# A change to a kernel

A Trainium2 kernel in raw Bass. Each change is traced through the code before it is run; then its result is given, and at the end why.

## The inputs

From the reference program:

~~~python
D_MODEL = 1024
BATCH = 1
SEQ = 512
DEPTH = 1
HEAD_DIM = 64
MIX_WIDTH = D_MODEL
ATTN_WIDTH = MIX_WIDTH // 2
ATTN_Q_HEADS = ATTN_WIDTH // HEAD_DIM
ATTN_KV_HEADS = 2
KV_WIDTH = ATTN_KV_HEADS * HEAD_DIM
WINDOW = 128
ATTN_BLOCK = 128
RWKV_WIDTH = MIX_WIDTH // 4
RWKV_HEADS = RWKV_WIDTH // HEAD_DIM
DECAY_LORA = 64
ICLR_LORA = 64
RWKV_LN_EPS = 64e-5
GLA_VAL_WIDTH = MIX_WIDTH // 4
GLA_HEADS = 4
GLA_VAL_DIM = GLA_VAL_WIDTH // GLA_HEADS
GLA_KEY_WIDTH = GLA_VAL_WIDTH // 2
GLA_KEY_DIM = GLA_KEY_WIDTH // GLA_HEADS
GLA_GATE_LORA = 16
GLA_GATE_NORMALIZER = 16.0
GLA_CHUNK = 64
IN_SPLITS = (ATTN_WIDTH, KV_WIDTH, KV_WIDTH, ATTN_WIDTH,
             3 * RWKV_WIDTH, RWKV_WIDTH,
             GLA_KEY_WIDTH, GLA_KEY_WIDTH, GLA_VAL_WIDTH, GLA_VAL_WIDTH)
IN_WIDTH = 2 * ATTN_WIDTH + 2 * KV_WIDTH + 4 * RWKV_WIDTH + 2 * GLA_KEY_WIDTH + 2 * GLA_VAL_WIDTH
NORM_EPS = 1e-6
DEPTH_2 = 2
N_META = 16
BLOCK_Q = 128
ROPE_THETA = 10000.0
RMS_EPS = 1e-6
def setup_inputs(seed=0):
    out = dict(first_inputs(seed))
    for name, value in second_inputs(seed + 1).items():
        if name != "x":
            out[name + "_2"] = value
    return out
def setup_inputs(seed=0):
    import zlib
    import numpy as np
    out = dict(_drawn_inputs(seed))
    spreads = {}
    factors = {'attn_sinks': 4.357,
     'rwkv_mu_w': 8.0,
     'rwkv_a0': 4.001,
     'rwkv_k_k': 5.165,
     'rwkv_k_a': 2.887,
     'rwkv_ln_w': 3.394,
     'rwkv_ln_b': 4.687,
     'gla_gk_b': 3.448,
     'gla_norm_w': 3.373,
     'da_lambda_q1_2': 8.0,
     'da_subln_2': 3.265,
     'dsa_norm_2': 4.327,
     'dsa_idx_k_norm_2': 5.623,
     'ffn_norm_2': 2.877,
     'ffn_conv_b_2': 2.923}
    for name, (base, spread) in spreads.items():
        noise = np.random.default_rng([zlib.crc32(name.encode()), seed]).standard_normal(out[name].shape)
        drawn = base * np.exp(spread * noise) if base else spread * noise
        out[name] = __import__('jax').numpy.asarray(drawn.astype(out[name].dtype))
    for name, factor in factors.items():
        out[name] = (out[name] * factor).astype(out[name].dtype)
    return out
~~~

## The kernel

This version passes the check below. Parts that the changes do not touch are left out, as marked.

~~~python
import math
from contextlib import ExitStack
import numpy as np
from concourse import mybir
P = 128
D = 1024
KT = D // P
T1 = 512
META = 16
T2 = T1 + META
HALF = T2 // 2
KEEP = META - 4
TK = T2 - KEEP
HALF_K = TK // 2
# ... lines 15 to 17 left out
W_RING = 4
SPLIT = 2
BIG = 1e30
# ... lines 21 to 36 left out
N_OUT = 8
# ... lines 38 to 40 left out
N_DOWN = 3 * KT
# ... lines 42 to 45 left out
S_DA = S_OUT1 + N_OUT
# ... lines 47 to 49 left out
S_DSA = S_DOWN0 + N_DOWN
# ... lines 51 to 54 left out
def build(nc, ins, out_t):
# ... lines 56 to 75 left out
        def link(self, ins):
            self.did(ins)
            self.settle()
    psum = ctx.enter_context(nc.psum_tensor("banks", [P, 8, 512], F32))
# ... lines 80 to 82 left out
    ones = sb("ones", [P, P])
# ... lines 84 to 86 left out
    rs = sb("rs", [P, T2])
    ada = sb("ada", [P, 24])
    small = sb("small", [P, 64])
# ... lines 90 to 95 stand in the diff
    fold = sb("fold", [P, P])
    F32R = mybir.dt.float32r
# ... lines 98 to 101 left out
    hn_raw = first.enter_context(nc.sbuf_tensor("hn_raw", [P, KT * (T2 + 1)], F32))
    hn1 = hn_raw[:, 0:KT * T2].rearrange("p (k t) -> p k t", k=KT)
    h1 = hn_raw[:, 0:KT * (T1 + 1)].rearrange("p (k t) -> p k t", k=KT)
# ... lines 105 to 236 left out
    hn_hi = sb("hn_hi", [P, KT, T2], F32R)
    hn_lo = sb("hn_lo", [P, KT, T2], F32R)
# ... lines 239 to 305 left out
    hi_loaded = [sem(f"hi_loaded{r}") for r in range(W_RING)]
    lo_summed = [sem(f"lo_summed{r}") for r in range(W_RING)]
# ... lines 308 to 320 left out
    S = {n: sem(n) for n in names}
    block = ctx.enter_context(nc.Block())
    def bank(b, n=T1):
        return psum[:, b, 0:n]
    def pair(g, parts=P):
        return psum[0:parts, 2 * (g % 3):2 * (g % 3) + 2, 0:HALF]
    def halves(v):
        return v.rearrange("p (a b) -> p a b", a=2)
# ... lines 329 to 358 left out
    OUT_BANKS = (2, 6, 1, 5, 3, 7, 0, 4)
# ... lines 360 to 379 left out
    EPS = 1e-6
# ... lines 381 to 386 left out
    G_QI, G_Q, G_K, G_V = 1, 5, 13, 21
# ... lines 388 to 434 left out
    def split_at(n):
        r = w_turn(n)[0]
        return w_hi[:, r, :], w_lo[:, r, :]
    END = (slice(META, META + T1 // 2), slice(META + T1 // 2, T2))
    def tokens(v):
        return slice((0, KEEP, META)[max(0, v - 4)], T2)
    def square_sum(v):
        return prob1(0) if v == 2 else u_c[:, 0, :]
    def square(v, k):
        if k == 0:
            return square_sum(v)
        return prob1(1 + k % 2) if v == 2 else sq[:, k % 2, :]
    def tensor_block2(pe):
        mm = nc.tensor.matmul
        def slot(n):
            r, count = w_turn(n)
            pe.wait_ge(lo_summed[r], count)
            return [w.rearrange("p (k m) -> p k m", k=KT) for w in split_at(n)]
        ALL = ((0, HALF), (HALF, T2))
        KEPT = ((KEEP, KEEP + HALF_K), (KEEP + HALF_K, T2))
        OUTPUT = ((META, T2),)
        def both(g, w, x, j, k, first, last, parts=ALL):
            for a, (lo, hi) in enumerate(parts):
                o = psum[:, 2 * (g % 3) + a, 0:hi - lo]
                mm(o, w[0][:, j, :], x[0][:, k, lo:hi], start=first, stop=False)
                mm(o, w[0][:, j, :], x[1][:, k, lo:hi], start=False, stop=False)
                ins_ = mm(o, w[1][:, j, :], x[0][:, k, lo:hi], start=False, stop=last)
            return ins_
        def norm_sum(v, parts=ALL):
# ... lines 464 to 467 left out
        def project(s0, groups, v, free, after=None, parts=ALL, between=None, parts_of=None, pair_of=lambda g: g):
# ... lines 469 to 622 left out
        def da_output():
# ... lines 624 to 631 left out
            for k in range(KT):
                pe.wait_ge(S["o_split"], k + 1)
                for g in range(2):
                    last = both(g, w[g], (o_hi, o_lo), k, k, k == 0, k == KT - 1)
                    if k == KT - 1:
                        last.then_inc(S["slot_used"], 1)
                if k + 2 < KT:
                    output_transposes(k + 2)
        def residual(s0, base, first_free, parts=ALL, first=0):
            for g in range(first, KT):
# ... lines 642 to 650 left out
                last.then_inc(S["slot_used"], 1)
        def residual_read(g, base):
            pe.wait_ge(S["res_done"], base + (7, 8, 6)[g])
        def ffn(i, v, s_up, s_down, base, up_parts=ALL, down_parts=ALL):
# ... lines 655 to 661 left out
            for g in range(KT - i):
# ... lines 663 to 666 left out
                for part in range(3):
                    w = slot(n)
                    for k in range(8 * part, min(8 * part + 8, FT)):
                        if g == 0:
                            pe.wait_ge(S["a_ready"], FT * i + k + 1)
# ... lines 672 to 679 stand in the diff
            if g < 0:
                return
# ... lines 682 to 688 left out
        def first_da_scores(g, k):
# ... lines 690 to 692 left out
                pe.wait_ge(S["v_ch"], N_DA - 2 - 16)
                da_scores(0)
# ... lines 695 to 707 stand in the diff
        v_transpose(7, 0)
        pe.wait_ge(S["once_dve"], 3)
# ... lines 710 to 715 left out
        def dsa_free(g):
# ... lines 717 to 719 left out
            if g == 7:
                pe.wait_ge(S["once_dve"], 9)
            g -= 3
            if g < G_QI:
                pe.wait_ge(S["once_dve"], 4)
            elif g < G_Q:
                pe.wait_ge(S["rope_read"], 8 + (g - G_QI) // 2 + 1)
            elif g < G_V:
                pe.wait_ge(S["rope_read"], 10 + (g - G_Q) // 2 + 1)
            else:
                pe.wait_ge(S["v_ch"], 8 + g + (g == N_DSA - 4) - G_V + 1)
        def index_key_sums():
            pe.wait_ge(S["once_act"], 2)
            pe.wait_ge(S["norm_var"], 5)
            mm(psum[:, 6, 0:T1], ones[:, :], prob1(0)[:, KEYS], start=True, stop=True).then_inc(S["once_pe"], 1)
        def index_weights():
            pe.wait_ge(S["once_dve"], 2)
# ... lines 737 to 739 left out
            last.then_inc(S["once_pe"], 1)
        def index_weights_turned():
            pe.wait_ge(S["once_dve"], 6)
            for n, w in TILES[1:]:
                last = mm(psum[0:w, 3, 8 * (n - 1):8 * n], wch[:, n * P:n * P + w], col("fold8", 0, 8), start=True, stop=True)
            last.then_inc(S["once_pe"], 1)
        def index_key_folded():
            pe.wait_ge(S["once_dve"], 7)
            mm(psum[:, 7, 0:T1], fold[:, :], k_own, start=True, stop=True).then_inc(S["once_pe"], 1)
        def index_scores(g, k):
# ... lines 750 to 761 left out
            else:
                for b in range(2):
                    pe.wait_ge(scattered[b], 128 * 5)
                pe.wait_ge(S["once_dve"], 9)
# ... lines 766 to 770 left out
        def dsa_after(g):
            if g == 1:
# ... lines 773 to 779 stand in the diff
                v_transpose(g - G_V - 1, 8)
        def dsa_parts(g):
            return (KEYS_PART,) if g < G_QI else (LATER_PART,) if g < G_Q else ALL
        KEYS_PART, LATER_PART = (META, T2), (P, T2)
        project(S_DSA, range(N_DSA), 4, dsa_free, dsa_after, between=index_scores, parts_of=dsa_parts, pair_of=dsa_pair)
# ... lines 785 to 789 left out
            pe.wait_ge(S["a_max"], DA_N + 2 * len(DSA_UNITS))
            pe.wait_ge(S["a_pt"], DA_N + len(DSA_UNITS))
# ... lines 792 to 799 stand in the diff
            o = psum[:, 2 * ((KT - 1) % 3) + a, 0:T1 // 2]
            for k in range(FT):
                if a == 0 and k % 8 == 0:
                    w.append(slot(N_SLOTS - 3 + k // 8))
                mm(o, w[k // 8][0][:, k % 8, :], a_hi[:, k, END[a]], start=k == 0, stop=False)
                mm(o, w[k // 8][0][:, k % 8, :], a_lo[:, k, END[a]], start=False, stop=False)
                last = mm(o, w[k // 8][1][:, k % 8, :], a_hi[:, k, END[a]], start=False, stop=k == FT - 1)
                if a == 1 and k == 3:
                    last_sum(0)
            last.then_inc(S["slot_used"], 1)
        last_sum(1)
    def pool_block2(pool):
        g = nc.gpsimd
        def high_load(n):
            if n >= N_SLOTS:
                return
            if n >= S_DA + W_RING:
                pool.wait_ge(S["slot_used"], n - W_RING + 1)
            g.dma_start(split_at(n)[0], ins["weights"][n]).then_inc(hi_loaded[w_turn(n)[0]], 16)
        def low_sum(n):
            if n >= N_SLOTS:
# ... lines 821 to 826 stand in the diff
                g.tensor_tensor(o_lo[:, k, :], oT[:, k, :], o_hi[:, k, :].bitcast(F32), ALU.subtract).then_inc(S["o_split"], 1)
        def rope_sums(i):
            pool.wait_ge(S["rope_read"], i + 1)
            g.tensor_tensor(rope_t(i, 0), rope_t(i, 0), rope_t(i, 1), ALU.subtract)
            g.tensor_tensor(rope_t(i, 3), rope_t(i, 3), rope_t(i, 2), ALU.add).then_inc(S["rope_done"], 1)
# ... lines 832 to 839 stand in the diff
            if n == S_DSA + 6:
                pool.wait_ge(S["norm_var"], 5)
                g.memset(qlast, 0.0).then_inc(S["zeroed"], 1)
# ... lines 843 to 849 stand in the diff
        if n >= N_SLOTS:
            return
        if n < S_DA:
            act.wait_ge(S["slot_used"], n - SPLIT + 1 if n >= S_SPLIT + SPLIT else S_IN1)
            act.wait_ge(*ring_loaded(n))
            nc.scalar.activation(ring_hi(n), ring_slot(n), ACT.Copy).then_inc(S["w_hi_done"], 1)
            return
        r, count = w_turn(n)
        act.wait_ge(hi_loaded[r], count)
        if n < S_DA + W_RING:
            act.wait_ge(S["slot_used"], S_DA)
# ... lines 861 to 869 stand in the diff
        def ahead(n):
            weight_high(act, n + W_RING - 1)
        def norm_tile(v, k, gain):
            t = tokens(v)
            if v < 6:
                A(hn_hi[:, k, t], h[:, k, t], ACT.Identity, scale=gain(k)).then_inc(S["x_hi"], 1)
            if k >= 3:
# ... lines 877 to 889 stand in the diff
                    ahead(s0 + parts * g + part)
                act.wait_ge(S["res_done"], base + g + 1)
                norm_tile(v, g, gain)
        def scatter(i, p, dst):
            act.wait_ge(S["rope_done"], i + 1)
            for r in range(4):
                m = 4 * p + r
                for half, src in enumerate((rope_t(i, 0), rope_t(i, 3))):
                    at = 64 * (m % 2) + 32 * half
                    act.dma_start(dst(m)[at:at + 32], src[32 * r:32 * r + 32, :]).then_inc(scattered[i % 2], 16)
        def to_tokens(j):
            act.wait_ge(S["v_tr"], 8 + j + 1)
            A(vtok[:, 0:4, j * P:(j + 1) * P], psum[:, 6, :].rearrange("p (n m) -> p n m", n=4), ACT.Copy)
            A(vtok[0:16, 4, j * P:(j + 1) * P], psum[0:16, 7, 0:P], ACT.Copy).then_inc(S["v_tok"], 1)
        def output_high(j, base, func=ACT.Copy, **kw):
            act.wait_ge(S["hd_tr"], base + j + 1)
            A(o_hi[:, j, 0:4 * P], turned(j), func, **kw).then_inc(S["o_hi"], 1)
        def last_high(layer, func=ACT.Copy, **kw):
            act.wait_ge(S["o_last_tr"], layer + 1)
            A(o_hi[:, :, 4 * P:T2], turned_last(), func, **kw).then_inc(S["o_last_hi"], 1)
        def da_exps(v):
# ... lines 911 to 914 left out
            for c in range(2):
# ... lines 916 to 919 left out
                A(dst, src, ACT.Exp, bias=stat[:, v % 4, c:c + 1], scale=-1.0, accum_out=esum[:, 2 * v + c:2 * v + c + 1]).then_inc(S["a_exp"], 1)
        def da_attention():
# ... lines 922 to 931 left out
            def square(hd):
                item = DA_ITEMS.index(hd)
                act.wait_ge(S["a_o"], item + 1)
                if item:
                    act.wait_ge(S["hd_sum"], item)
                if hd is None:
                    A(osq[:, 4, :], otok[:, 4, 0:P], ACT.Square).then_inc(S["hd_sq"], 1)
                else:
                    A(osq[:, 0:4, :], otok[:, 0:4, hd * P:(hd + 1) * P], ACT.Square).then_inc(S["hd_sq"], 1)
            def root(batch, a, b):
                act.wait_ge(S["hd_var"], batch + 1)
                A(oroot[:, a:b], oroot[:, a:b], ACT.Sqrt).then_inc(S["hd_std"], 1)
# ... lines 944 to 967 left out
        def dsa_attention():
            def copy(v):
# ... lines 970 to 973 left out
                if p is None:
                    A(pt2[:, v % 2, 0, :], psum[:, 4, :], ACT.Copy)
                    A(pt2[0:16, v % 2, 1, 0:P], psum[0:16, 5, 0:P], ACT.Copy).then_inc(S["a_pt"], 1)
                else:
                    A(pt2[:, v % 2, :, 0:keys(n)], psum[:, 4:6, 0:keys(n)], ACT.Copy).then_inc(S["a_pt"], 1)
            def high(first, end):
                for p in range(first, end):
                    act.wait_ge(S["a_o"], outputs_done(max(DSA_UNITS.index((p, 3)), LAST_AT[1])))
                    A(o_hi[:, p, :], oT[:, p, :], ACT.Copy).then_inc(S["o_hi"], 1)
# ... lines 983 to 990 left out
        def ffn(i, v, s_up):
            t = tokens(v + 1)
            def product_high(m):
                act.wait_ge(S["prod_done"], FT * i + m + 1)
                A(a_hi[:, m, t], u_c[:, (2 * m + 1) % 4, t], ACT.Copy).then_inc(S["a_hi_done"], 1)
            for g in range(N_UP):
                ahead(s_up + g)
# ... lines 998 to 1002 left out
                elif g:
                    product_high(g // 2 - 1)
            product_high(FT - 1)
        act.wait_ge(S["meta_in"], 16)
# ... lines 1007 to 1019 stand in the diff
            ahead(S_DA + 2 * i + 1)
        scatter(7, 3, to_k)
        for g in range(16, N_DA):
# ... lines 1023 to 1025 left out
            ahead(S_DA + g)
# ... lines 1027 to 1032 left out
        ahead(S_DSA)
        act.wait_ge(S["slot_used"], S_DSA + 1)
        A(prob1(0)[:, KEYS], bank(0), ACT.Square).then_inc(S["once_act"], 1)
        norm_root(4)
        ahead(S_DSA + 1)
        act.wait_ge(S["once_dve"], 5)
        A(k_inv, k_inv, ACT.Sqrt).then_inc(S["once_act"], 1)
        for g in range(2, N_DSA):
# ... lines 1041 to 1044 left out
            for u in range(*IDX_AT.get(g + 1, (0, 0))):
                act.wait_ge(S["i_sc"], u + 1)
                for c in range(2):
                    if u >= 2:
                        act.wait_ge(S["i_acc"], 2 * (u - 2) + c + 1)
                    A(idx_relu(u, c), idx_bank(u, c), ACT.Relu, scale=0.125).then_inc(S["i_relu"], 1)
# ... lines 1051 to 1060 left out
        A(stat2[:, 6:7], ones[:, 0:1], ACT.Sqrt)
        residual(6, S_DOWN1, 3, 24, groups=KT - 1)
# ... lines 1063 to 1076 stand in the diff
    def vector_block2(ve, st):
        V = nc.vector
        def norm_tile(v, k, gain):
            t = tokens(v)
            if v < 6:
# ... lines 1082 to 1104 stand in the diff
        def tables_times(f):
            st.did(V.tensor_scalar(cosT, cosT, f, None, ALU.mult))
            st.link(V.tensor_scalar(sinT, sinT, f, None, ALU.mult))
        rs2 = halves(rs[:, :])
        cos2, sin2 = halves(cosT), halves(sinT)
        def rope(i, s0, g):
            ve.wait_ge(S["slot_used"], s0 + g + 2)
            if i >= 2:
                ve.wait_ge(scattered[i % 2], 128 * (i // 2))
            if i in (8, 9):
                a, b = (psum[:, 2 * (x % 3), 0:NL] for x in (g, g + 1))
                c, s = cosT[:, LATER], sinT[:, LATER]
                x0, x1, x2, x3 = whole = [rope_t(i, j)[:, LATER] for j in range(4)]
            else:
                a, b = pair(g), pair(g + 1)
                c, s = cos2, sin2
                whole = [rope_t(i, j) for j in range(4)]
                x0, x1, x2, x3 = (halves(x) for x in whole)
            V.tensor_tensor(x0, a, c, ALU.mult)
            V.tensor_tensor(x1, b, s, ALU.mult)
            V.tensor_tensor(x2, a, s, ALU.mult)
            V.tensor_tensor(x3, b, c, ALU.mult).then_inc(S["rope_read"], 1)
            if i >= 10:
                return
            ve.wait_ge(S["rope_read"], i + 1)
            V.tensor_tensor(whole[0], whole[0], whole[1], ALU.subtract)
            V.tensor_tensor(whole[3], whole[3], whole[2], ALU.add).then_inc(S["rope_done"], 1)
        def da_values():
# ... lines 1133 to 1136 left out
            for j in range(8):
# ... lines 1138 to 1142 left out
                ve.wait_ge(S["slot_used"], S_DA + 16 + j + 1)
                V.tensor_tensor(halves(vch[:, j % 2, :]), pair(16 + j), rs2, ALU.mult).then_inc(S["v_ch"], 1)
# ... lines 1145 to 1182 left out
        def da_attention():
# ... lines 1184 to 1206 left out
            def scale(hd):
# ... lines 1208 to 1245 left out
        def dsa_soft(v):
# ... lines 1247 to 1250 left out
            if p is None:
                V.tensor_tensor_reduce(out=halves(dsa_prob(v, 0)), in0=psum[:, 2 * (v % 2):2 * (v % 2) + 2, 0:HALF], in1=halves(sel[:, 3, :]),
                                       scale=-0.125, scalar=BIG, op0=ALU.add, op1=ALU.min, accum_out=stat[:, v % 4, 0:1]).then_inc(S["a_max"], 2)
            else:
                bias = sel[:, n - 1, 0:keys(n)] if n else causalf[:, :]
# ... lines 1256 to 1297 left out
        def residual(v, s0, parts, base, gain=None, groups=KT):
            for g in range(groups):
                ve.wait_ge(S["slot_used"], s0 + parts * (g + 1))
                x = h[:, g, tokens(v)]
                if v < 5:
                    V.tensor_tensor(halves(x), halves(x), pair(g), ALU.add).then_inc(S["res_done"], 1)
                elif v == 5:
                    V.tensor_tensor(halves(x), halves(x), kept_pair(g), ALU.add).then_inc(S["res_done"], 1)
# ... lines 1306 to 1308 left out
        def ffn(i, v, s_up, s_down, base, gain=None):
# ... lines 1310 to 1317 left out
            for g in range(N_UP):
                n = N_UP * i + g
                ve.wait_ge(S["slot_used"], s_up + g + 1)
                if i == 0:
                    V.tensor_tensor(halves(u_in[:, g % 4, 2:T2 + 2]), pair(g), rs2, ALU.mult).then_inc(S["u_evac"], 1)
                else:
                    V.tensor_tensor(halves(u_in[:, g % 4, KEEP + 2:T2 + 2]), kept_pair(g), halves(rs[:, KEEP:T2]), ALU.mult).then_inc(S["u_evac"], 1)
# ... lines 1325 to 1334 left out
                    V.tensor_tensor(c, u_c[:, (g - 1) % 4, t], c, ALU.mult).then_inc(S["prod_done"], 1)
                elif g:
# ... lines 1337 to 1345 stand in the diff
                st.did(V.scalar_tensor_tensor(out=y1(g), in0=y1(g), scalar=small[:, 16 + g:17 + g], in1=rs[:, 0:T1], op0=ALU.mult, op1=ALU.mult))
            if 0 < g <= KT:
# ... lines 1348 to 1351 left out
        ve.wait_ge(S["once_act"], 1)
        st.link(V.tensor_tensor(stat2[:, 4:5], stat2[:, 3:4], stat2[:, 2:3], ALU.subtract))
        st.did(V.tensor_scalar(stat2[:, 4:5], stat2[:, 4:5], -LAMBDA_INIT, None, ALU.add))
        st.link(V.tensor_scalar(stat2[:, 5:6], col("subln"), 1.0 - LAMBDA_INIT, None, ALU.mult))
        norm_scale(2)
        ve.wait_ge(S["rope_in"], 48)
        st.did(V.scalar_tensor_tensor(out=cosT, in0=cosT, scalar=-0.125, in1=rs[:, :], op0=ALU.mult, op1=ALU.mult))
        st.link(V.scalar_tensor_tensor(out=sinT, in0=sinT, scalar=-0.125, in1=rs[:, :], op0=ALU.mult, op1=ALU.mult))
        for i in range(8):
            if i == 4:
                tables_times(-8.0)
            rope(i, S_DA, 2 * i)
            if i == 0:
                V.tensor_tensor(wi_w, wi_w, col("dsa_norm", 0, 8).rearrange("p (k o) -> p k o", o=1).to_broadcast([P, KT, 32]), ALU.mult).then_inc(S["once_dve"], 1)
# ... lines 1366 to 1373 left out
        ve.wait_ge(S["slot_used"], S_DSA + 1)
        V.tensor_scalar(k_own, bank(0), col("idx_norm"), col("half_sign"), ALU.mult, ALU.mult).then_inc(S["once_dve"], 1)
        st.link(V.tensor_tensor(k_rs, rs[:, KEYS], rs[:, KEYS], ALU.mult))
        scale_tables()
        ve.wait_ge(S["once_pe"], 2)
        st.link(V.scalar_tensor_tensor(out=k_inv, in0=bank(6), scalar=1.0 / P, in1=k_rs, op0=ALU.mult, op1=ALU.mult))
        V.tensor_scalar(k_inv, k_inv, EPS, None, ALU.add).then_inc(S["once_dve"], 1)
        ve.wait_ge(S["once_act"], 3)
        st.link(V.reciprocal(k_inv, k_inv))
        st.did(V.tensor_tensor(k_rs[0:64], cosT[0:64, KEYS], k_inv[0:64], ALU.mult))
        st.link(V.tensor_tensor(k_rs[64:P], sinT[64:P, KEYS], k_inv[64:P], ALU.mult))
        ve.wait_ge(S["once_pe"], 3)
        V.tensor_tensor(wch[:, LATER], psum[:, 5, 0:NL], rs[:, LATER], ALU.mult).then_inc(S["once_dve"], 1)
# ... lines 1387 to 1399 stand in the diff
            x = sel[0:w, n - 1, META:keys(n)]
            for c in range(2):
# ... lines 1402 to 1444 left out
        for j in range(8):
            ve.wait_ge(S["slot_used"], S_DSA + G_V + j + 1)
            if j >= 2:
                ve.wait_ge(S["v_tr"], 8 + j - 1)
            V.tensor_tensor(halves(vch[:, j % 2, :]), pair(dsa_pair(G_V + j)), rs2, ALU.mult).then_inc(S["v_ch"], 1)
# ... lines 1450 to 1456 left out
        ffn(1, 5, S_UP1, S_DOWN1, 24)
        last = KT - 1
# ... lines 1459 to 1471 stand in the diff
        def final(a, tiles):
            ve.wait_ge(S["final_done"], a * (KT + 1) + 1)
            for k in tiles:
                if k < KT - 1:
                    ve.wait_ge(S["x_hi"], KT * 6 + k + 1)
                    V.tensor_tensor(h[:, k, END[a]], h[:, k, END[a]], rs[:, END[a]], ALU.mult).then_inc(S["final_done"], 1)
                else:
# ... lines 1479 to 1491 stand in the diff
    def _(sp):
# ... lines 1493 to 1499 left out
        def refill(n):
            if n < S_IN1 + RING1:
                sp.wait_ge(S["slot_used"], n - RING + 1)
            elif n < S_SPLIT + RING1:
                sp.wait_ge(S["slot_used"], n - RING1 + 1)
# ... lines 1505 to 1541 left out
        def store(a, k, end):
            sp.wait_ge(S["final_done"], (KT + 1) * a + 1 + end)
            sp.dma_start(out_t[:, k:end, END[a].start - META:END[a].stop - META], h[:, k:end, END[a]]).then_inc(S["out_stored"], 16)
# ... lines 1545 to 1549 left out
    def _(pe):
        mm = nc.tensor.matmul
        def slot(n):
            pe.wait_ge(*ring_loaded(n))
            return ring_slot(n).rearrange("p (k m) -> p k m", k=KT)
# ... lines 1555 to 1634 left out
        def s1_scores(u):
            n, g = units[u]
            lo = max(0, n - 1) * P
# ... lines 1638 to 1899 left out
        for g in range(N_OUT):
            w = split_slot(S_OUT1 + g)
            for j, k in enumerate(MIX_ORDER):
                if g == 0:
# ... lines 1904 to 1911 stand in the diff
        g = nc.gpsimd
        g.memset(zb[:, :, 0:1], 0.0).then_inc(S["zeroed"], 1)
# ... lines 1914 to 1923 left out
        pool.wait_ge(S["slot_used"], S_IN1 + N_IN1)
# ... lines 1925 to 1943 left out
    def _(act):
        A = nc.scalar.activation
# ... lines 1946 to 1958 stand in the diff
        for k in range(KT):
            act.wait_ge(S["hn_ready"], k + 1)
            A(h1_hi(k), h1[:, k, 1:T1 + 1], ACT.Copy).then_inc(S["x_hi"], 1)
        weight_high(act, S_SPLIT)
        weight_high(act, S_SPLIT + 1)
        def take(item):
            if item == 1:
                act.wait_ge(S["slot_used"], S_SPLIT)
            elif item < 8 and item != 0:
                act.wait_ge(S["slot_used"], S_IN1 + item)
            elif item == 0:
                act.wait_ge(S["lora_done"], 1)
            elif item < 13:
                act.wait_ge(S["lora_done"], 2 + item - 8)
            else:
                act.wait_ge(S["slot_used"], S_IN1 + item - 6 + 1)
            return in_bank(item)
        def evac(dst, item, func=ACT.Copy, part=slice(0, P), **kw):
            return A(dst, in_bank(item)[part], func, **kw)
        def ahead(g):
            act.wait_ge(S["slot_used"], S_IN1 + g + 1)
            weight_high(act, S_IN1 + g + SPLIT)
# ... lines 1981 to 1996 left out
        for j in range(2):
            take(8 + j)
            evac(sg[:, j, :], 8 + j, ACT.Sigmoid, bias=col("w0", j)).then_inc(done, 1)
        for j in range(2):
            take(10 + j)
            evac(asig[:, j, :], 10 + j, ACT.Sigmoid, bias=col("a0", j)).then_inc(done, 1)
        take(12)
        evac(gz, 12, ACT.Identity, bias=col("gk_b")).then_inc(done, 1)
        for j in range(4):
# ... lines 2006 to 2008 left out
            if j == 0:
                act.wait_ge(S["g_absz"], 1)
                st.link(A(norm_tmp[:, 0:T1], norm_tmp[:, 0:T1], ACT.Exp))
                A(norm_tmp[:, 0:T1], norm_tmp[:, 0:T1], ACT.Ln, bias=1.0).then_inc(S["g_ln"], 1)
        act.wait_ge(S["v1_trans"], 1)
        A(v1tok, psum[:, 7, 0:512].rearrange("p (a b) -> p a b", a=4), ACT.Copy).then_inc(S["v1_tok"], 1)
# ... lines 2015 to 2072 left out
        A(r_dec, sg, ACT.Copy, scale=-math.exp(-0.5)).then_inc(S["r_pointwise"], 1)
# ... lines 2074 to 2084 left out
        A(r_e[:, E_DEC], r_dec, ACT.Exp).then_inc(S["r_pointwise"], 1)
        for c in range(4):
            act.wait_ge(S["g_ops"], c + 1)
            A(g_o[:, 0:2, c * P:(c + 1) * P], psum[:, c % 2, 0:2 * P].rearrange("p (j t) -> p j t", j=2), ACT.Copy).then_inc(S["g_ost"], 1)
# ... lines 2089 to 2091 left out
        for j in range(2):
            act.wait_ge(S["g_ovar"], j + 1)
            A(g_cols[:, 8 * j:8 * j + 8], g_cols[:, 8 * j:8 * j + 8], ACT.Sqrt).then_inc(S["g_osq"], 1)
        def r_tokens(k):
            act.wait_ge(S["r_tokps"], k + 1)
            m = 2 * TURNS[k]
            A(r_tok[:, m:m + 2, :, :], psum[:, 4 * (k % 2) + 3, :].rearrange("p (u q m) -> p u q m", u=2, q=4), ACT.Copy).then_inc(S["r_toksb"], 1)
# ... lines 2099 to 2110 left out
        for i in range(2):
            act.wait_ge(S["r_wps"], 2 + 2 * i + 2)
            r_copy(r_wt, i, 1, scale=-1.0).then_inc(S["r_wsb"], 1)
            act.wait_ge(S["r_ups"], i + 1)
            r_copy(r_ub, i, 3).then_inc(S["r_usb"], 1)
        def out_high(k):
            A(mix_hi(k), mix[:, k, :], ACT.Copy).then_inc(S["x_hi"], 1)
        for i in range(2):
            act.wait_ge(S["r_yps"], i + 1)
            A(sg[:, i, :], r_bank(i, 2), ACT.Copy).then_inc(S["r_ysb"], 1)
# ... lines 2121 to 2128 left out
        for i in range(2):
            act.wait_ge(S["r_norm_dve"], i + 3)
            A(r_cols[:, 16 + 8 * i:24 + 8 * i], r_cols[:, 16 + 8 * i:24 + 8 * i], ACT.Sqrt).then_inc(S["r_norm_act"], 1)
# ... lines 2132 to 2137 left out
        for g in range(N_OUT):
            act.wait_ge(S["slot_used"], S_OUT1 + g + 1)
            if g + SPLIT < N_OUT:
                weight_high(act, S_OUT1 + g + SPLIT)
# ... lines 2142 to 2154 stand in the diff
    @block.vector
    def _(ve):
        V = nc.vector
# ... lines 2158 to 2168 stand in the diff
        ve.wait_ge(S["params_in"], 16)
        for q in range(4):
# ... lines 2171 to 2174 left out
            for j in range(2):
                V.tensor_scalar(h1[:, k + j, 1:T1 + 1], h1[:, k + j, 1:T1 + 1], small[:, 8 + k + j:9 + k + j], ada[:, 4 * q + j:4 * q + j + 1],
                                ALU.mult, ALU.add).then_inc(S["hn_ready"], 1)
            if q:
                ve.wait_ge(S["hn_ready"], k)
                for j in (k - 2, k - 1):
                    V.tensor_tensor(zb_d(j), h1[:, j, 0:T1], h1[:, j, 1:T1 + 1], ALU.subtract).then_inc(S["shift_diff"], 1)
        ve.wait_ge(S["hn_ready"], KT)
        for k in range(KT - 2, KT):
            V.tensor_tensor(zb_d(k), h1[:, k, 0:T1], h1[:, k, 1:T1 + 1], ALU.subtract).then_inc(S["shift_diff"], 1)
# ... lines 2185 to 2189 left out
        ve.wait_ge(S["slot_used"], S_SPLIT)
        ve.wait_ge(S["shift_diff"], KT)
        for k in range(KT):
            ve.wait_ge(S["x_hi"], k + 1)
            V.tensor_tensor(h1_lo(k), h1[:, k, 1:T1 + 1], h1_hi(k).bitcast(F32), ALU.subtract).then_inc(S["hn_ready"], 1)
# ... lines 2195 to 2211 left out
        V.scalar_tensor_tensor(out=norm_tmp[:, 0:T1], in0=gz, scalar=-1.0, in1=gz, op0=ALU.mult, op1=ALU.min).then_inc(S["g_absz"], 1)
        weight_low(ve, S_IN1 + 7 + SPLIT)
        ve.wait_ge(S["g_ln"], 1)
        st.link(V.scalar_tensor_tensor(out=gz, in0=gz, scalar=0.0, in1=norm_tmp[:, 0:T1], op0=ALU.min, op1=ALU.subtract))
# ... lines 2216 to 2432 left out
        for i in range(2):
            ve.wait_ge(S["r_norm_act"], i + 3)
            V.reciprocal(r_cols[:, 16 + 8 * i:24 + 8 * i], r_cols[:, 16 + 8 * i:24 + 8 * i]).then_inc(S["r_norm_dve"], 1)
# ... lines 2436 to 2444 left out
        def add_squares(g):
            ve.wait_ge(S["norm_sq"], KT + g + 1)
            if g > 1:
                ve.wait_ge(S["y_sum"], g - 1)
            V.tensor_tensor(hn1[:, 0, 0:T1], hn1[:, 0, 0:T1], hn1[:, g, 0:T1], ALU.add).then_inc(S["y_sum"], 1)
        for g in range(N_OUT - SPLIT):
            if g > 1:
                add_squares(g - 1)
            weight_low(ve, S_OUT1 + g + SPLIT)
        add_squares(N_OUT - SPLIT - 1)
        V.tensor_copy(identb[:, :], ident[:, :])
        V.tensor_scalar(causalb[:, :], causalf[:, :], -1.0, None, ALU.mult)
        V.tensor_copy(eye16b[0:16, :].rearrange("p (a m) -> p a m", a=8), ident[0:16, 0:16].rearrange("p (a m) -> p a m", a=1).to_broadcast([16, 8, 16]))
        ve.wait_ge(S["gate_used"], N_GATE)
# ... lines 2459 to 2465 stand in the diff
def _groups(w):
    k, m = w.shape
# ... lines 2468 to 2602 left out
~~~

## The check

Each version is built for the chip and then run in the instruction-level simulator with its race detector on. The run must end, and the outputs must be finite and agree with the reference within bounds. A version can fail by a data race, a semaphore race, a deadlock, NaN or inf, wrong values, a read of memory that it has not written, or a refusal by the build. The simulator fills memory that was never written with NaN and refuses most reads of bytes that still belong to an earlier tile.

## Change 1, to the kernel above

~~~diff
--- before.py
+++ after.py
@@ -90,6 +90,7 @@
     stat = sb("stat", [P, 4, 8])
     stat2 = sb("stat2", [P, 8])
     nlam = stat2[:, 4:5]
+    eps_col = stat2[:, 7:8]
     wtok = sb("wtok", [P, 4, 8])
     top8 = sb("top8", [P, 8])
     causalf = sb("causalf", [P, P])
@@ -672,8 +673,6 @@
                         last = both(g, w, (a_hi, a_lo), k % 8, k, k == 0, k == FT - 1, down_parts)
                     last.then_inc(S["slot_used"], 1)
                     n += 1
-        pe.wait_ge(S["once_dve"], 1)
-        mm(psum[:, 0, 0:2], ones[:, :], stat2[:, 0:2], start=True, stop=True).then_inc(S["once_pe"], 1)
         pe.wait_ge(S["once_act"], 1)
         def da_free(g):
             g -= 3
@@ -695,13 +694,28 @@
             if g == N_DA - 1 and k == 3:
                 pe.wait_ge(S["v_ch"], N_DA - 1 - 16)
                 da_scores(1)
-        first_two = [slot(S_DA), slot(S_DA + 1)]
+        first_two = [[w.rearrange("p (k m) -> p k m", k=KT) for w in split_at(S_DA + g)] for g in range(2)]
+        def weight_rests(k, last):
+            for g in range(2):
+                if k == 0:
+                    pe.wait_ge(lo_summed[g], 16)
+                for a, (lo, hi) in enumerate(ALL):
+                    ins_ = mm(psum[:, 2 * g + a, 0:hi - lo], first_two[g][1][:, k, :], hn_hi[:, k, lo:hi], start=False, stop=last)
+                if last:
+                    ins_.then_inc(S["slot_used"], 1)
+        for g in range(2):
+            pe.wait_ge(hi_loaded[g], 16)
         for k in range(KT):
             pe.wait_ge(S["hn_ready"], hn_base(2) + k + 1)
             for g in range(2):
-                last = both(g, first_two[g], (hn_hi, hn_lo), k, k, k == 0, k == KT - 1)
-                if k == KT - 1:
-                    last.then_inc(S["slot_used"], 1)
+                for a, (lo, hi) in enumerate(ALL):
+                    o = psum[:, 2 * g + a, 0:hi - lo]
+                    mm(o, first_two[g][0][:, k, :], hn_hi[:, k, lo:hi], start=k == 0, stop=False)
+                    mm(o, first_two[g][0][:, k, :], hn_lo[:, k, lo:hi], start=False, stop=False)
+            if k > 1:
+                weight_rests(k - 2, False)
+        weight_rests(KT - 2, False)
+        weight_rests(KT - 1, True)
         norm_sum(2)
         project(S_DA, range(2, N_DA), 2, da_free, da_after, between=first_da_scores)
         da_scores(2)
@@ -773,7 +787,7 @@
                 index_key_sums()
             if g == 2:
                 index_weights()
-            if g == 3:
+            if g == G_Q - 1:
                 index_key_folded()
                 index_weights_turned()
             if g > G_V:
@@ -792,8 +806,10 @@
         residual(S_DSAO, 16, dsa_o_free, KEPT)
         ffn(1, 5, S_UP1, S_DOWN1, 24, KEPT, OUTPUT)
         def last_sum(a):
-            pe.wait_ge(S["sq_used"], (KT - 1) * 5 + a)
-            mm(psum[:, 6 + a, 0:T1 // 2], ones[:, :], square_sum(6)[:, END[a]], start=True, stop=True).then_inc(S["norm_sum"], 1)
+            pe.wait_ge(S["sq_used"], (KT - 1) * 5 - 1)
+            mm(psum[:, 6 + a, 0:T1 // 2], ones[:, :], square_sum(6)[:, END[a]], start=True, stop=False)
+            pe.wait_ge(S["norm_sq"], KT * 7 + a)
+            mm(psum[:, 6 + a, 0:T1 // 2], ones[:, :], square(6, KT - 1)[:, END[a]], start=False, stop=True).then_inc(S["norm_sum"], 1)
         pe.wait_ge(S["res_done"], 24 + KT - 3)
         w = []
         for a in range(2):
@@ -821,6 +837,11 @@
                 return
             pool.wait_ge(S["w_negated"], n - S_DA + 1)
             g.dma_start(split_at(n)[1], ins["weights"][n], accum_op=ALU.add).then_inc(lo_summed[w_turn(n)[0]], 16)
+        def square_added(k):
+            pool.wait_ge(S["norm_sq"], 2 * KT + k + 1)
+            if k > 1:
+                pool.wait_ge(S["sq_used"], k - 1)
+            g.tensor_tensor(square_sum(2), square_sum(2), square(2, k), ALU.add).then_inc(S["sq_used"], 1)
         def output_rests(base):
             for k in range(KT):
                 pool.wait_ge(S["o_hi"], base + k + 1)
@@ -832,8 +853,14 @@
         pool.wait_ge(S["hn_ready"], 3 * KT)
         for n in range(S_DA, S_DA + W_RING):
             high_load(n)
-        for n in range(S_DA, S_DA + W_RING - 1):
-            low_sum(n)
+        for k in range(KT):
+            if k % 2 == 0:
+                if k == 0:
+                    low_sum(S_DA)
+                if k < 6:
+                    low_sum(S_DA + 1 + k // 2)
+            if k:
+                square_added(k)
         pool.wait_ge(S["norm_var"], 3)
         g.memset(da_qlast, 0.0).then_inc(S["zeroed"], 1)
         for n in range(S_DA, N_SLOTS):
@@ -843,7 +870,8 @@
             if n == S_DSAO:
                 output_rests(8)
             high_load(n + W_RING)
-            low_sum(n + W_RING - 1)
+            if n > S_DA:
+                low_sum(n + W_RING - 1)
             if n - S_DSA in SUMS_AT:
                 rope_sums(SUMS_AT.index(n - S_DSA) + 10)
     def weight_high(act, n):
@@ -861,9 +889,6 @@
         nc.scalar.activation(split_at(n)[1], split_at(n)[0].bitcast(F32), ACT.Copy, scale=-1.0).then_inc(S["w_negated"], 1)
     def act_block2(act, st):
         A = nc.scalar.activation
-        act.wait_ge(S["once_pe"], 1)
-        A(stat2[:, 2:4], psum[:, 0, 0:2], ACT.Exp).then_inc(S["once_act"], 1)
-        A(stat2[:, 6:7], ones[:, 0:1], ACT.Ln)
         act.dma_start(cosT, ins["cosT"]).then_inc(S["rope_in"], 16)
         act.dma_start(sinT, ins["sinT"]).then_inc(S["rope_in"], 16)
         act.dma_start(wi_w, ins["wi"]).then_inc(S["rope_in"], 16)
@@ -877,13 +902,11 @@
                 act.wait_ge(S["sq_used"], (KT - 1) * (v - 2) + k - 2)
             A(square(v, k)[:, t], h[:, k, t], ACT.Square).then_inc(S["norm_sq"], 1)
         def norm_root(v):
-            act.wait_ge(S["norm_var"], v + 1)
-            r = rs[:, tokens(v)]
+            act.wait_ge(S["norm_sum"], v + 1)
+            r = halves(rs[:, tokens(v)])
+            A(r, psum[:, 6:8, 0:HALF if v < 5 else HALF_K], ACT.Sqrt, scale=1.0 / D, bias=eps_col).then_inc(S["norm_std"], 1)
             if v == 2:
-                st.link(A(r, r, ACT.Ln))
-                A(r, r, ACT.Exp, scale=-0.5).then_inc(S["norm_std"], 1)
-            else:
-                A(r, r, ACT.Sqrt).then_inc(S["norm_std"], 1)
+                A(stat2[:, 6:7], ones[:, 0:1], ACT.Exp)
         def residual(v, s0, parts, base, gain=None, groups=KT):
             for g in range(groups):
                 for part in range(parts):
@@ -1007,13 +1030,15 @@
         for k in range(KT):
             act.wait_ge(S["x1_done"], k + 1)
             norm_tile(2, k, lambda k: col("da_norm", k))
+            if k == 3:
+                weight_high(act, S_DA + W_RING - 1)
         def to_plain_q(m):
             return qs[:, m // 2, :]
         def to_k(m):
             return kz[:, m // 2, :]
         for i in range(8):
-            ahead(S_DA + 2 * i)
             if i:
+                ahead(S_DA + 2 * i)
                 scatter(i - 1, (i - 1) % 4, to_plain_q if i <= 4 else to_k)
             if i == 0:
                 norm_root(2)
@@ -1063,14 +1088,15 @@
         for k in range(KT - 1):
             A(h[:, k, META:T2], h[:, k, META:T2], ACT.Identity, scale=col("final_norm", k)).then_inc(S["x_hi"], 1)
         act.wait_ge(S["sq_used"], (KT - 1) * 4 + KT - 3)
+        def last_root(a):
+            act.wait_ge(S["norm_sum"], 7 + a)
+            A(rs[:, END[a]], psum[:, 6 + a, 0:T1 // 2], ACT.Sqrt, scale=1.0 / D, bias=eps_col).then_inc(S["norm_std"], 1)
         for a in range(2):
             act.wait_ge(S["res_done"], 24 + KT + a)
             A(square(6, KT - 1)[:, END[a]], h[:, KT - 1, END[a]], ACT.Square).then_inc(S["norm_sq"], 1)
             if a == 0:
-                act.wait_ge(S["norm_var"], 7)
-                A(rs[:, END[0]], rs[:, END[0]], ACT.Sqrt).then_inc(S["norm_std"], 1)
-        act.wait_ge(S["norm_var"], 8)
-        A(rs[:, END[1]], rs[:, END[1]], ACT.Sqrt).then_inc(S["norm_std"], 1)
+                last_root(0)
+        last_root(1)
     def weight_low(ve, n):
         ve.wait_ge(S["w_hi_done"], n - S_SPLIT + 1)
         nc.vector.tensor_tensor(ring_lo(n), ring_slot(n), ring_hi(n).bitcast(F32), ALU.subtract).then_inc(S["w_split_d"], 1)
@@ -1082,23 +1108,16 @@
                 ve.wait_ge(S["x_hi"], KT * v + k + 1)
                 V.scalar_tensor_tensor(out=hn_lo[:, k, t], in0=h[:, k, t], scalar=gain(k), in1=hn_hi[:, k, t].bitcast(F32),
                                        op0=ALU.mult, op1=ALU.subtract).then_inc(S["hn_ready"], 1)
-            if k:
+            if k and v > 2:
                 ve.wait_ge(S["norm_sq"], KT * v + k + 1)
                 if k > 1:
                     ve.wait_ge(S["sq_used"], (KT - 1) * (v - 2) + k - 1)
                 V.tensor_tensor(square_sum(v)[:, t], square_sum(v)[:, t], square(v, k)[:, t], ALU.add).then_inc(S["sq_used"], 1)
         def norm_scale(v):
-            ve.wait_ge(S["norm_sum"], v + 1)
+            ve.wait_ge(S["norm_std"], v + 1)
             r = rs[:, tokens(v)]
-            if v < 5:
-                V.tensor_scalar(halves(r), psum[:, 6:8, 0:HALF], 1.0 / D, EPS, ALU.mult, ALU.add).then_inc(S["norm_var"], 1)
-            elif v == 5:
-                V.tensor_scalar(halves(r), psum[:, 6:8, 0:HALF_K], 1.0 / D, EPS, ALU.mult, ALU.add).then_inc(S["norm_var"], 1)
-            else:
-                V.tensor_scalar(r, psum[:, 6, 0:T1], 1.0 / D, EPS, ALU.mult, ALU.add).then_inc(S["norm_var"], 1)
-            ve.wait_ge(S["norm_std"], v + 1)
-            if v != 2:
-                st.link(V.reciprocal(r, r))
+            V.reciprocal(r, r).then_inc(S["norm_var"], 1)
+            ve.wait_ge(S["norm_var"], v + 1)
         def scale_tables():
             st.did(V.tensor_tensor(cosT, cosT, rs[:, :], ALU.mult))
             st.link(V.tensor_tensor(sinT, sinT, rs[:, :], ALU.mult))
@@ -1337,9 +1356,9 @@
                     product_rest(g // 2 - 1)
             product_rest(FT - 1)
             residual(v + 1, s_down, 3, base, gain, KT - i)
-        ve.wait_ge(S["norm_sum"], 2)
-        V.tensor_scalar(rs[:, 0:T1], bank(1), 1.0 / D, 1e-6, ALU.mult, ALU.add).then_inc(S["norm_var"], 1)
         ve.wait_ge(S["norm_std"], 2)
+        V.reciprocal(rs[:, 0:T1], rs[:, 0:T1]).then_inc(S["norm_var"], 1)
+        ve.wait_ge(S["norm_var"], 2)
         scaled = st.n
         for g in range(KT + 2):
             if g < KT:
@@ -1387,13 +1406,13 @@
         ve.wait_ge(S["once_dve"], 4)
         V.tensor_tensor(k_own, k_own, k_rs, ALU.mult).then_inc(S["once_dve"], 1)
         rope(8, S_DSA, G_QI)
+        rope(9, S_DSA, G_QI + 2)
         ve.wait_ge(S["once_pe"], 5)
         V.tensor_copy(ki2[:, KEYS], bank(7)).then_inc(S["once_dve"], 1)
         for n, w in TILES[1:]:
             last = V.tensor_scalar(wtok[0:w, n - 1, :], psum[0:w, 3, 8 * (n - 1):8 * n], 8.0 ** -0.5, None, ALU.mult)
         last.then_inc(S["once_dve"], 1)
         ve.wait_ge(S["once_dve"], 9)
-        rope(9, S_DSA, G_QI + 2)
         def index_sums(u):
             n, p = IDX_UNITS[u]
             w = TILES[n][1]
@@ -1459,13 +1478,6 @@
         def last_residual(a):
             ve.wait_ge(S["slot_used"], N_SLOTS - 2 + a)
             V.tensor_tensor(h[:, last, END[a]], h[:, last, END[a]], psum[:, 2 * (last % 3) + a, 0:T1 // 2], ALU.add).then_inc(S["res_done"], 1)
-        def last_squares(a):
-            ve.wait_ge(S["norm_sq"], KT * 7 + a)
-            ve.wait_ge(S["sq_used"], last * 4 + last - 1)
-            V.tensor_tensor(square_sum(6)[:, END[a]], square_sum(6)[:, END[a]], square(6, last)[:, END[a]], ALU.add).then_inc(S["sq_used"], 1)
-        def last_variance(a):
-            ve.wait_ge(S["norm_sum"], 7 + a)
-            V.tensor_scalar(rs[:, END[a]], psum[:, 6 + a, 0:T1 // 2], 1.0 / D, EPS, ALU.mult, ALU.add).then_inc(S["norm_var"], 1)
         def last_inverse(a):
             ve.wait_ge(S["norm_std"], 7 + a)
             V.reciprocal(rs[:, END[a]], rs[:, END[a]]).then_inc(S["final_done"], 1)
@@ -1479,13 +1491,9 @@
                     V.scalar_tensor_tensor(out=h[:, k, END[a]], in0=h[:, k, END[a]], scalar=col("final_norm", k), in1=rs[:, END[a]],
                                            op0=ALU.mult, op1=ALU.mult).then_inc(S["final_done"], 1)
         last_residual(0)
-        last_squares(0)
-        last_variance(0)
         last_inverse(0)
         final(0, range(KT))
         last_residual(1)
-        last_squares(1)
-        last_variance(1)
         last_inverse(1)
         final(1, range(KT))
     @block.sync
@@ -1904,8 +1912,14 @@
                     pe.wait_ge(S["hn_ready"], 2 * KT + j + 1)
                 last = three(bank(OUT_BANKS[g]), w, k, mix_hi(k), mix_lo(k), j == 0, j == KT - 1)
             last.then_inc(S["slot_used"], 1)
-        pe.wait_ge(S["y_sum"], KT - 1)
-        mm(bank(1), ones[:, :], hn1[:, 0, 0:T1], start=True, stop=True).then_inc(S["norm_sum"], 1)
+            if g == N_OUT - 2:
+                pe.wait_ge(S["once_dve"], 1)
+                pe.wait_ge(S["norm_sq"], KT + 1)
+                mm(psum[:, OUT_BANKS[0], 0:2], ones[:, :], stat2[:, 0:2], start=True, stop=True).then_inc(S["once_pe"], 1)
+        pe.wait_ge(S["y_sum"], KT - 2)
+        mm(bank(1), ones[:, :], hn1[:, 0, 0:T1], start=True, stop=False)
+        pe.wait_ge(S["norm_sq"], 2 * KT)
+        mm(bank(1), ones[:, :], hn1[:, KT - 1, 0:T1], start=False, stop=True).then_inc(S["norm_sum"], 1)
         tensor_block2(pe)
     @block.gpsimd
     def _(pool):
@@ -1946,13 +1960,14 @@
         st = Steps(act, S["act_step"])
         act.wait_ge(S["c_in"], 16)
         act.wait_ge(S["zero_cols"], 2)
+        st.link(A(eps_col, ones[:, 0:1], ACT.Copy, scale=EPS))
         A(c_pad[:, :, 0:1], c_col.rearrange("p (k o) -> p k o", o=1), ACT.Silu).then_inc(S["c_silu"], 1)
         for k in range(KT):
             if k % 4 == 0:
                 act.wait_ge(S["x_in_2" if k else "x_in"], 16)
             A(hn1[:, k, 0:T1], h[:, k, META:T2], ACT.Square).then_inc(S["norm_sq"], 1)
-        act.wait_ge(S["norm_var"], 1)
-        A(rs[:, 0:T1], rs[:, 0:T1], ACT.Sqrt).then_inc(S["norm_std"], 1)
+        act.wait_ge(S["norm_sum"], 1)
+        A(rs[:, 0:T1], bank(1), ACT.Sqrt, scale=1.0 / D, bias=eps_col).then_inc(S["norm_std"], 1)
         for q in range(4):
             act.wait_ge(S["slot_used"], 4 * q + 4)
             A(ada_row[:, q, :], psum[:, 2 + q, :], ACT.Copy).then_inc(S["ada_copied"], 1)
@@ -2142,13 +2157,14 @@
             if g < N_OUT - 1:
                 A(y1(g), bank(OUT_BANKS[g]), ACT.Copy)
             A(hn1[:, g, 0:T1], bank(OUT_BANKS[g]), ACT.Square).then_inc(S["norm_sq"], 1)
-            if g == 0:
-                A(stat2[:, 6:7], ones[:, 0:1], ACT.Ln)
+            if g == N_OUT - 2:
+                act.wait_ge(S["once_pe"], 1)
+                A(stat2[:, 2:4], psum[:, OUT_BANKS[0], 0:2], ACT.Exp).then_inc(S["once_act"], 1)
+                A(stat2[:, 6:7], ones[:, 0:1], ACT.Sqrt)
         A(y1(N_OUT - 1), bank(OUT_BANKS[N_OUT - 1]), ACT.Copy)
         weight_high(act, S_DA)
-        act.wait_ge(S["norm_var"], 2)
-        st.link(A(rs[:, 0:T1], rs[:, 0:T1], ACT.Ln))
-        A(rs[:, 0:T1], rs[:, 0:T1], ACT.Exp, scale=-0.5).then_inc(S["norm_std"], 1)
+        act.wait_ge(S["norm_sum"], 2)
+        A(rs[:, 0:T1], bank(1), ACT.Sqrt, scale=1.0 / D, bias=eps_col).then_inc(S["norm_std"], 1)
         for n in range(S_DA + 1, S_DA + W_RING - 1):
             weight_high(act, n)
         act_block2(act, st)
@@ -2158,11 +2174,10 @@
         st = Steps(ve, S["dve_step"])
         V.memset(ones[:, :], 1.0).then_inc(S["zero_cols"], 1)
         V.memset(c_pad, 0.0).then_inc(S["zero_cols"], 1)
-        ve.wait_ge(S["norm_sum"], 1)
-        V.tensor_scalar(rs[:, 0:T1], bank(1), 1.0 / D, 1e-6, ALU.mult, ALU.add).then_inc(S["norm_var"], 1)
+        V.memset(h1[:, :, 0:1], 0.0)
         ve.wait_ge(S["norm_std"], 1)
-        V.memset(h1[:, :, 0:1], 0.0)
-        st.link(V.reciprocal(rs[:, 0:T1], rs[:, 0:T1]))
+        V.reciprocal(rs[:, 0:T1], rs[:, 0:T1]).then_inc(S["norm_var"], 1)
+        ve.wait_ge(S["norm_var"], 1)
         for k in range(KT):
             st.did(V.tensor_tensor(h1[:, k, 1:T1 + 1], h[:, k, META:T2], rs[:, 0:T1], ALU.mult))
         st.settle()
@@ -2459,7 +2474,7 @@
         st.link(V.tensor_tensor(ada[:, 16:24], ada[:, 16:24], col("ada_b", 16, 8), ALU.add))
         st.link(V.tensor_tensor(small[:, 16:24], ada[:, 16:24], col("norm_post", 0, 8), ALU.mult))
         V.tensor_tensor(stat2[:, 0:2], col("lam_q", 0, 2), col("lam_k", 0, 2), ALU.mult).then_inc(S["once_dve"], 1)
-        for g in range(N_OUT - SPLIT, N_OUT):
+        for g in range(N_OUT - SPLIT, N_OUT - 1):
             add_squares(g)
         vector_block2(ve, st)
     ctx.close()
~~~

### Trace

1. The hunks in order.
 - `eps_col = stat2[:, 7:8]` is named.
 - PE block 2: the lambda matmul is removed. `first_two` runs on high weights first, with `weight_rests` following on banks 0-3.
 - `index_key_folded` moves to g = G_Q - 1.
 - `last_sum` becomes two matmuls on banks 6+a.
 - Pool gains `square_added`, and `low_sum` is interleaved with it.
 - ACT: the lambda Exp is removed, `norm_root` reads banks 6-7 with bias `eps_col`, `weight_high(S_DA+3)` moves, and `last_root` appears.
 - DVE: `norm_tile` drops the v=2 sums. `norm_scale` becomes reciprocal only. `rope(9)` moves earlier, and `last_squares` and `last_variance` go.
 - PE output loop: the lambda matmul goes to bank OUT_BANKS[0]=2, and the norm sum is split on bank 1.
 - ACT prologue: it writes `eps_col` and takes the root straight from bank 1.
 - DVE prologue: `V.memset(h1[:, :, 0:1], 0.0)` now stands before `ve.wait_ge(S["norm_std"], 1)`. The squares loop is shortened.

2. `eps_col`: is it written before it is read as bias? ACT waits `zero_cols` >= 2, so `ones` is filled, then runs `st.link(A(eps_col, ones[:, 0:1], ACT.Copy, scale=EPS))`. `link` calls `did` and `settle`, so the same-engine read is ordered. Column 7 is apart from the dummy column 6 and from 0:6. The printed link closes this.

3. First two slots. PE waits `hi_loaded[g]` 16, runs the high products with start at k=0 in banks 0-3, then `weight_rests(0..5)` inside the loop at k=2..7, then 6, then 7 with stop. Each rest for k=0 waits `lo_summed[g]` 16. `slot_used` is raised once per g after the last matmul, so Pool's `high_load(S_DA+4)` cannot overwrite the slot early. One accumulation group exists per bank, and the norm sum uses 6 and 7. Counts agree.

4. Could Pool and ACT block each other? Pool order: low_sum 0, low_sum 1, square 1, low_sum 2, square 2, square 3, low_sum 3, squares 4 to 7. The fourth low_sum needs `w_negated` 4, issued by ACT after norm_tile(2,3), which needs `sq_used` >= 1, already given by square 1. norm_tile(2,7) needs 5, and squares 1 to 5 supply it. The ring index is not skipped: n = S_DA omits low_sum(S_DA+3), done earlier, and n = S_DA+1 does S_DA+4. No cycle there. `norm_sq` targets 16+k+1 match 8+8 earlier squares.

5. Output loop. At g=6 PE waits `once_dve` 1 and `norm_sq` 9, so bank 2 has been squared by ACT, and the earlier Copy precedes it in the strict FIFO queue. ACT at g=6 waits `once_pe` 1. DVE reaches `once_dve` after add_squares(5), which needs `norm_sq` 14, from ACT's g=5. The `gate_used` producer is left out. `y_sum` totals six, g=1..6, matching `KT - 2`. The matmul then adds `hn1[:, KT - 1]` after `norm_sq` 16. The later start in bank 2 sits behind `once_act` 1.

6. `norm_var`: increments 1, 2, then v=2..5 give 3..6. Pool's waits for 3 and 5 remain reachable. The waits for 7 and 8 are gone with their increments. `norm_var` now follows ACT's read of banks 6-7, so PE's wait for 5 before writing bank 6 still covers that read.

7. The DVE prologue. The old order was: wait `norm_sum` 1, variance, wait `norm_std` 1, memset of column 0 of `h1`, reciprocal. The new order is memset `ones`, memset `c_pad`, memset `h1[:, :, 0:1]`, then the wait. Which bytes are these? `hn1 = hn_raw[:, 0:KT * T2]` has stride 528, and `h1 = hn_raw[:, 0:KT * (T1 + 1)]` has stride 513. Both begin at element 0 of the same tensor.
 - h1 column 0, k=0: element 0, which is `hn1[:, 0, 0]`.
 - k=1: element 513, in the gap 512..527.
 - k=2: element 1026, inside `hn1[:, 1]` = 528..1039.
 - k=7: element 3591, inside `hn1[:, 6]` = 3168..3679.
 So seven of the eight columns lie on bytes that the squares occupy.

8. Is the memset ordered against ACT's squares? ACT runs `A(hn1[:, k, 0:T1], h[:, k, META:T2], ACT.Square)` for k = 0..7 behind `c_in`, `zero_cols` >= 2 and `x_in`. The two `zero_cols` increments belong to the memsets of `ones` and `c_pad`, both before the h1 memset. The h1 memset carries no increment, so nothing can wait for its completion. In the other direction DVE has no wait ahead of it: `norm_std` 1 stands after. The two writes of element 0 are unordered. PE's norm matmuls, which feed `norm_sum` 1, likewise read the squares with no order against this memset.

9. Could the timing hide it? If the memset runs first, ACT overwrites the zeros with squares. `h1[:, k, 1:T1 + 1]` never rewrites column 0, yet `zb_d(j)` reads `h1[:, j, 0:T1]`, so the first token's shift would use a square instead of zero. If it runs later, it destroys squares that the norm sum needs. Neither order is correct, and the race detector meets the unordered pair first.

10. Remaining places, briefly. `last_sum(a)` waits `sq_used` 34, the v=6 running sum through k=6, and `norm_sq` 56+a for the last square. That matches the removed DVE waits. `rope(9)` writes through rope_t(9) after `scattered[1]` 512, a wait inside rope. Its move ahead of the `once_pe` 5 copy could matter to PE's order, but `index_key_folded` now comes at G_Q-1=4, and `slot_used` for G_QI+3=4 is raised before that callback if it follows its group. The project body is left out.

11. Weighing: the moved memset is an unordered write-write pair on `hn_raw` on every schedule, at the very start of the kernel. Wrong values would follow from it later, but the race is met before any output comparison. The forecast is a data race.

Verdict before the run: it fails with a data race (chance of passing: 3 in 100).

### Result

The version failed with a data race.

~~~text
RaceCondition: Single-core race (core 0)
WRITE(hn_raw) without proper synchronization with prior op WRITE(hn_raw) which is DVE instruction #3, but this WRITE is only synchronized with DVE instructions through #2.
Prior Instruction I-16679 : DVE Memset out=[dt.float32@hn_raw_set:[[4232, 128], [513, 8]]] mode=Const constant=0 
Current Instruction I-14720 : ACT Activation wait:S[x_in]>=16 out=[dt.float32@hn_raw_set:[[4232, 128], [1, 512]]] in=[dt.float32@h_set+16:[[4224, 128], [1, 512]], 0, 1, 0] func=ActivationFunctionType.Square  update:S[norm_sq]++1
~~~

## Trying a fix

Steps 7 and 8 found it: the prior write, DVE instruction #3, is the memset with pattern `[513, 8]`, the columns of `h1`; ACT's Square into `hn_raw` is ordered only through #2, `c_pad`. The memset must follow the norm's reads, which `norm_std` 1 supplies.

~~~diff
--- before.py
+++ after.py
@@ -2175,6 +2175,6 @@
         V.memset(ones[:, :], 1.0).then_inc(S["zero_cols"], 1)
         V.memset(c_pad, 0.0).then_inc(S["zero_cols"], 1)
+        ve.wait_ge(S["norm_std"], 1)
         V.memset(h1[:, :, 0:1], 0.0)
-        ve.wait_ge(S["norm_std"], 1)
         V.reciprocal(rs[:, 0:T1], rs[:, 0:T1]).then_inc(S["norm_var"], 1)
         ve.wait_ge(S["norm_var"], 1)
~~~

ACT's root raises `norm_std` 1 after `norm_sum` 1, which follows PE's reads of all eight squares, so the memset then touches free bytes. The later `norm_var` wait sits behind memset and reciprocal in DVE's queue. No count changes and no cycle appears. The remaining risk is a second fault that the early race hid, most likely in the moved `rope(9)`, the Pool sums or the split matmuls, whose surroundings are partly left out; their printed counts agree. Chance of passing: 86 in 100.

The patched version passed the check.

The run confirms that waiting for `norm_std` 1 before the memset removes the reported race, and that no second fault shows in the simulator; the patched version was not run on a chip. The patch cures the fault. It gives up only the memset's overlap with the wait. The forecast's "follows PE's reads of all eight squares" rests on left-out lines. Hunks such as the moved `rope(9)` passed only together, so none is proven alone.

## Why change 1 failed

The deciding rule, from the code, is that two views of one raw tensor can share bytes, and a wait orders only the instructions that stand behind it. Before the change the memset stood after the waits for `norm_sum` 1 and `norm_std` 1, so the root's signal protected the squares until the sum (its PE lines are left out) had likely read them.

A chip would likely be harmed too (not run). With the likely early memset, squares overwrite seven of the eight zeros, no printed line rewrites column 0, and `zb_d(j)` reads `h1[:, j, 0:T1]`. The Trainium skill's overview says that engines run in parallel and meet only through semaphores.

The trace in hindsight. The forecast was right, by the true cause. Steps 7 and 8 decided it: the aliasing strides, then the missing order.

Step 8, "so nothing can wait for its completion", is false: a later DVE increment such as the reciprocal's `norm_var` can cover it, and the patched version's memset has no increment either.

Step 9, "Neither order is correct", is false: a memset after the norm sum has read the squares is correct, and the patched version has that order.

Steps 5 (`gate_used`) and 10 (the project body) rested partly on left-out lines. The patched version keeps everything else in the change, so the doubts about `rope(9)`, the weight rests and the split sums are settled for the simulator only.

To carry over. When a write moves above a wait, work out which elements of the raw tensor it touches through every view of it. Then check that the waits left above it still order it after the other view's earlier writers and readers of those elements.
